# A change to a kernel

A Trainium2 kernel in raw Bass for eight cores. Each change is traced through the code before it is run; then its result is given, and at the end why.

## The inputs

From the reference program:

~~~python
D_MODEL = 1024
BATCH = 16
SEQ = 2048
DEPTH = 2
DEC_BATCH = 128
DEC_SEQ = 8
PAST_LEN = 16384
PAGE_SIZE = 128
N_HEADS = 8
N_KV_HEADS = 2
HEAD_DIM = 64
GQA_GROUP = N_HEADS // N_KV_HEADS
ATTN_WIDTH = N_HEADS * HEAD_DIM
KV_WIDTH = N_KV_HEADS * HEAD_DIM
POOL_WINDOWS = (2, 4, 8, 16)
POOL_WIDTH = D_MODEL - ATTN_WIDTH
POOL_GROUP = POOL_WIDTH // len(POOL_WINDOWS)
POOL_HIST = max(POOL_WINDOWS) - 1
MIX_WIDTH = ATTN_WIDTH + POOL_WIDTH
IN_WIDTH = ATTN_WIDTH + 2 * KV_WIDTH + POOL_WIDTH
WINDOW = 128
BLOCK = WINDOW
ROT_DIM = HEAD_DIM // 4
ROPE_THETA = 500000.0
D_FF = 4 * D_MODEL
N_META = 16
RMS_EPS = 1e-5
kernel_name = "hymba_pool_swa_sink_hybrid_step"
def setup_inputs(seed: int = 0) -> dict:
    key = jax.random.key(seed)
    ks = jax.random.split(key, 17)
    n = lambda k, s, sc=1.0: jax.random.normal(k, s, jnp.float32) * sc
    return {
        "x_prompt": n(ks[0], (BATCH, SEQ, D_MODEL)),
        "x_sample": n(ks[1], (DEC_BATCH, DEC_SEQ, D_MODEL)),
        "cache_k": n(ks[2], (DEPTH, DEC_BATCH, WINDOW, N_KV_HEADS, HEAD_DIM)),
        "cache_v": n(ks[3], (DEPTH, DEC_BATCH, WINDOW, N_KV_HEADS, HEAD_DIM)),
        "state_pool": n(ks[4], (DEPTH, DEC_BATCH, POOL_HIST, POOL_WIDTH)),
        "meta_tokens": n(ks[5], (N_META, D_MODEL)),
        "ln1": 1.0 + n(ks[6], (DEPTH, D_MODEL), 0.02),
        "w_in": n(ks[7], (DEPTH, D_MODEL, IN_WIDTH), D_MODEL ** -0.5),
        "attn_sinks": n(ks[8], (DEPTH, N_HEADS), 0.5),
        "pool_w": n(ks[9], (DEPTH, len(POOL_WINDOWS), POOL_GROUP, POOL_GROUP), POOL_GROUP ** -0.5),
        "pool_scale": 1.0 + n(ks[10], (DEPTH, POOL_WIDTH), 0.1),
        "w_out": n(ks[11], (DEPTH, MIX_WIDTH, D_MODEL), MIX_WIDTH ** -0.5),
        "ln2": 1.0 + n(ks[12], (DEPTH, D_MODEL), 0.02),
        "w_up": n(ks[13], (DEPTH, D_MODEL, D_FF), D_MODEL ** -0.5),
        "w_down": n(ks[14], (DEPTH, D_FF, D_MODEL), D_FF ** -0.5),
        "ln_f": 1.0 + n(ks[15], (D_MODEL,), 0.02),
    }
~~~

## The kernel

This version passes the check below. Parts that the changes do not touch are left out, as marked.

~~~python
import contextlib
import numpy as np
import ml_dtypes
import concourse.bass as bass
import concourse.mybir as mybir
from concourse.bass_utils import run_bass_kernel_spmd
F32 = mybir.dt.float32
BF16 = mybir.dt.bfloat16
AF = mybir.ActivationFunctionType
ALU = mybir.AluOpType
AX = mybir.AxisListType
D = 1024
L = 2
# ... lines 14 to 17 left out
SCALE = 0.125
EPS = 1e-5
# ... lines 20 to 27 left out
class Buf:
    def __init__(self, name):
        self.name = name
        self.writers = []
        self.gen_base = []
        self.readers = []
        self.sem = None
        self.cnt = 0
        self.excl = False
# ... lines 37 to 39 left out
class Sched:
# ... lines 41 to 44 left out
    def op(self, eng, fn, reads=(), writes=(), pwrites=(), dma=0, sembuf=None, cost=None, nbytes=0, after=()):
        o = Op()
        o.eng, o.fn, o.dma, o.ndma, o.sembuf = eng, fn, bool(dma), dma, sembuf
# ... lines 48 to 51 left out
        o.cost = (cost if cost is not None else DEFAULT_COST[eng], nbytes)
# ... lines 53 to 74 left out
        for b in writes:
            b.writers = [o.idx]
            b.gen_base = [o.idx]
            b.readers = []
        for b in pwrites:
            b.writers.append(o.idx)
        return o.idx
# ... lines 82 to 88 stand in the diff
    n = len(ops)
    succ = [[] for _ in range(n)]
    indeg = [0] * n
    for o in ops:
        indeg[o.idx] = len(o.deps)
        for d in o.deps:
            succ[d].append(o.idx)
    ready_t = [0.0] * n
    pend = {e: set() for e in ENGS}
    for o in ops:
# ... lines 99 to 105 stand in the diff
        best = None
        for e in ENGS:
            if not pend[e]:
                continue
            tfree = eng_free[e]
            cand = min((max(tfree, ready_t[i]), ops[i].cls, i) for i in pend[e])
            k2 = (cand[0], cand[2])
            if best is None or k2 < best[0]:
                best = (k2, e)
        (st, idx), e = best
        pend[e].discard(idx)
        o = ops[idx]
# ... lines 118 to 125 stand in the diff
            eng_free[e] = fin
        o.start, o.end = st, fin
        order[e].append(idx)
        done += 1
        for s_ in succ[idx]:
# ... lines 131 to 137 left out
def lower(nc, sched, stack, final_bufs):
# ... lines 139 to 150 left out
    for e in ENGS:
        for idx in order[e]:
# ... lines 153 to 159 left out
            elif o.has_dep:
                key = (o.eng, o.epoch)
                if key not in esem:
                    esem[key] = newsem("e_%s_%d" % key)
# ... lines 164 to 203 left out
    return np.asarray(a, dtype=np.float32).astype(ml_dtypes.bfloat16)
def make_consts():
# ... lines 206 to 220 left out
    for T in range(4):
# ... lines 222 to 231 left out
    for g, w in enumerate(WINS):
        own = ((t - tp >= 0) & (t - tp < w)).astype(np.float32) / w - (tp == t)
# ... lines 234 to 242 left out
        s_, i_ = t // 8, t % 8
        so = ((sp_ == s_) & (i_ - ip_ >= 0) & (i_ - ip_ < w)).astype(np.float32) / w - (tp == t)
        B[12 + g] = so
        for hh in range(2):
# ... lines 247 to 255 left out
    for ti in range(18):
# ... lines 257 to 270 left out
class Banks:
    def __init__(self, free):
        self.free = list(free)
    def take(self, n):
        if len(self.free) < n:
            return None
        got, self.free = self.free[:n], self.free[n:]
        return got
# ... lines 279 to 286 left out
    def give(self, *banks):
        self.free.extend(banks)
def build_program():
    nc = bass.Bass("TRN2", target_bir_lowering=False)
    dt_in = lambda n, s, d=F32: nc.dram_tensor(n, list(s), d, kind="ExternalInput").ap()
# ... lines 292 to 296 left out
    ck = dt_in("ck", [L, 16, 128, 128])
    cv = dt_in("cv", [L, 16, 128, 128])
    stp = dt_in("stp", [L, 16, 15, 512])
    w_in = dt_in("w_in", [L, D, 1280])
    w_out = dt_in("w_out", [L, D, D])
# ... lines 302 to 304 left out
    gbc = dt_in("gbc", [L, 2, 128, D])
    pscale = dt_in("pscale", [128, L * 4])
    sinkb = dt_in("sinkb", [128, L * 8])
    sinkc = dt_in("sinkc", [128, L * 2])
    lnf = dt_in("lnf", [128, D])
    ident_d = dt_in("ident", [128, 128], BF16)
    masks_d = dt_in("masks", [128, 7, 256], BF16)
    bmat_d = dt_in("bmat", [128, 28, 128], BF16)
# ... lines 313 to 326 left out
    S = Sched()
    stack = contextlib.ExitStack()
    allbufs = []
    def sb(name, shape, dt=F32):
        t = stack.enter_context(nc.sbuf_tensor("s_" + name, list(shape), dt))
        b = Buf(name)
        allbufs.append(b)
        return t, b
    def sbn(name, n, shape, dt=F32):
        ts, bs = [], []
        for i in range(n):
            t, b = sb("%s%d" % (name, i), shape, dt)
            ts.append(t)
            bs.append(b)
        return ts, bs
    h_t, h_b = sbn("h", NSLOT, [128, D])
    xn2T_t, _ = sbn("xn2T", 2, [128, 8, 512], BF16)
    xn2T_b = [[Buf("xn2T_%d_%d" % (q, j)) for j in range(4)] for q in range(2)]
# ... lines 345 to 351 stand in the diff
    ident_t, ident_b = sb("ident", [128, 128], BF16)
    masks_t, masks_b = sb("masks", [128, 7, 256], BF16)
    bmat_t, bmat_b = sb("bmat", [128, 28, 128], BF16)
    rope_t, rope_b = sb("rope", [128, 18, 32])
    lnf_t, lnf_b = sb("lnf", [128, D])
    g_t, g_b = sbn("gbc", 2, [128, D])
    pscale_t, pscale_b = sb("pscale", [128, L * 4])
    sinkb_t, sinkb_b = sb("sinkb", [128, L * 8])
    sinkc_t, sinkc_b = sb("sinkc", [128, L * 2])
    eps_t, eps_b = sb("eps", [128, 1])
    xhat_t, xhat_b = sbn("xhat", 2, [128, D], BF16)
    xnT_t, xnT_b = sbn("xnT", 2, [128, 8, 128], BF16)
# ... lines 364 to 371 stand in the diff
    mix_t, mix_b = sbn("mixT", 2, [128, 8, 128], BF16)
    d_t, d_b = sb("dbf", [128, 4, 128], BF16)
    st_t, st_b = sbn("stat", 8, [128, 64])
    st_b2 = [Buf("statb%d" % i) for i in range(8)]
    st_b3 = [Buf("statc%d" % i) for i in range(8)]
    st_g = [[[Buf("statg%d_%d_%d" % (i, g, k)) for k in range(3)] for g in range(2)] for i in range(8)]
# ... lines 378 to 385 stand in the diff
    ps_t = [ps_all[:, i, :] for i in range(8)]
    ps_b = [Buf("ps%d" % i) for i in range(8)]
    for b in ps_b:
        b.excl = True
    UPB, DNB = (0, 1), (2, 3)
    banks = Banks((4, 5, 6, 7))
# ... lines 392 to 404 left out
    def dmas(eng, pairs, reads=(), writes=(), sembuf=None, after=()):
        def fn(e):
            return [e.dma_start(out=o, in_=i) for (o, i) in pairs]
        return S.op(eng, fn, reads=reads, writes=writes, dma=len(pairs), sembuf=sembuf, after=after,
                    cost=(0.1 if eng == "sp" else 1.0) * len(pairs), nbytes=sum(max(_nbytes(o), _nbytes(i)) for (o, i) in pairs))
    def dma(eng, out, in_, reads=(), writes=(), sembuf=None, after=()):
        return dmas(eng, [(out, in_)], reads=reads, writes=writes, sembuf=sembuf, after=after)
    def act(fn, reads, writes, pw=(), cost=None):
        return S.op("act", fn, reads=reads, writes=writes, pwrites=pw, cost=cost)
    def dve(fn, reads, writes, pw=(), cost=None):
        return S.op("dve", fn, reads=reads, writes=writes, pwrites=pw, cost=cost)
    def pe(fn, reads, writes, pw=(), cost=None):
        return S.op("pe", fn, reads=reads, writes=writes, pwrites=pw, cost=cost)
# ... lines 418 to 423 left out
    first_pe = []
    preloaded = set()
    def load_x(l, ti, hs):
        early = [first_pe[-2]] if l == 0 and 2 <= len(first_pe) < 8 else []
        if l == 1:
            dma("sp", h_t[hs][:], hs_d[ti], reads=[hs_db[ti]], writes=[h_b[hs]], sembuf=h_b[hs])
        elif ti == 0:
            dve(lambda e: e.memset(h_t[hs][:], 0.0), [], [h_b[hs]])
            dma("sp", h_t[hs][112:128, :], meta, writes=[h_b[hs]], sembuf=h_b[hs])
        elif ti == 33:
            dma("sp", h_t[hs][:], x_s, writes=[h_b[hs]], sembuf=h_b[hs])
        else:
            seq, r = divmod(ti - 1, 16)
            dma("sp", h_t[hs][:], x_p[seq, r * 128:(r + 1) * 128, :], writes=[h_b[hs]], sembuf=h_b[hs], after=early)
    def load_att_weights(l):
        dma("sp", g_t[0][:], gbc[l, 0], writes=[g_b[0]], sembuf=g_b[0])
        if l == 0:
            dma("pool", win_t[:], w_in[l].rearrange("(k p) n -> p k n", p=128), writes=[win_b], sembuf=win_b)
            dma("pool", pw_t[:], pool_w[l].rearrange("g c e -> c g e"), writes=[pw_b], sembuf=pw_b)
            dma("pool", wout_t[:], w_out[l].rearrange("(k p) n -> p k n", p=128), writes=[wout_b], sembuf=wout_b)
        else:
# ... lines 445 to 451 stand in the diff
        return w_dn[l][p * 512:(p + 1) * 512, :].rearrange("(c p) n -> p c n", p=128)
    converts = [(win_d.rearrange("p (k n) -> p k n", k=8), w_in[1].rearrange("(k p) n -> p k n", p=128), win_db),
                (wout_d.rearrange("p (k n) -> p k n", k=8), w_out[1].rearrange("(k p) n -> p k n", p=128), wout_db)]
    for p_ in range(NPIECE):
        converts.append((up_d[1, p_].rearrange("p (k n) -> p k n", k=8), up_src(1, p_), up_db[1][p_]))
        converts.append((dn_d[1, p_].rearrange("p (c n) -> p c n", c=4), dn_src(1, p_), dn_db[1][p_]))
    n_cvt = [0]
    def convert_next():
# ... lines 460 to 467 left out
        dma("pool", out, in_, writes=[db, cvt_b[i % 2]], sembuf=cvt_b[i % 2], after=[last])
    SEQ_M = [(l, m) for l in range(L) for m in range(len(MACROS[l]))]
    def load_up(gp):
# ... lines 471 to 476 left out
        if l == 0 and m < 2:
            dma("pool", wup_t[s][:], up_src(l, p), writes=[wup_b[s]], sembuf=wup_b[s])
            if m == 1:
                dma("sp", up_d[l, p], flat, reads=[wup_b[s]], writes=[up_db[l][p]], sembuf=wst_b[0][s])
        else:
            dma("pool", flat, up_d[l, p], reads=[up_db[l][p]], writes=[wup_b[s]], sembuf=wup_b[s])
    def load_dn(gp):
# ... lines 484 to 489 left out
        if l == 0 and m < 2:
            dma("pool", wdn_t[s][:], dn_src(l, p), writes=[wdn_b[s]], sembuf=wdn_b[s])
            if m == 1:
                dma("sp", dn_d[l, p], flat, reads=[wdn_b[s]], writes=[dn_db[l][p]], sembuf=wst_b[1][s])
# ... lines 494 to 501 left out
        return dict(kind="prompt", seq=seq, r=r, rope=1 + r, mask=(1 if r == 0 else 0))
# ... lines 503 to 506 left out
    def prev_slot(ti):
        info = tile_info(ti)
# ... lines 509 to 512 left out
    def stat_i(par):
        k = "stat%d" % par
        i = 4 * par + cnt[k] % 4
        cnt[k] += 1
        return i
    def norm_T(hs, gi, dstT, dstT_b, par, bank):
        i = stat_i(par)
        sT, sB = st_t[i], st_b[i]
# ... lines 521 to 533 left out
            return r
        t_op = pe(tr, [xhb, ident_b], [ps_b[bank]], cost=0.45)
        if gi == 0:
            first_pe.append(t_op)
        act(lambda e: e.activation(out=dstT[:, 0:4, :], in_=trps[:, 0:512].rearrange("p (k t) -> p k t", k=4), func=AF.Copy),
# ... lines 539 to 552 stand in the diff
        while True:
            bk = banks.take(1)
            if bk:
# ... lines 556 to 561 stand in the diff
            if len(banks.free) >= 3:
                pair = banks.take_adjacent()
                if pair:
                    break
            yield False
# ... lines 567 to 579 left out
        qk, qkb = qk_t[par], qk_b[par]
# ... lines 581 to 584 left out
        ri = info["rope"]
# ... lines 586 to 596 left out
        if is_out:
# ... lines 598 to 603 left out
            if kind == "prompt":
                sq = info["seq"]
                dmas("sp", [(nkp[l, sq], kvf_t[:, 0:128]), (nvp[l, sq], kvf_t[:, 128:256])], reads=[kvf_b], sembuf=kvf_b)
                dma("sp", npp[l, sq], uf_t[113:128, :], reads=[uf_b], sembuf=uf_b)
            else:
# ... lines 609 to 612 left out
                dmas("sp", pairs, reads=[kvf_b], sembuf=kvf_b)
                dmas("sp", [(nps[l, s_, 7:15, :], uf_t[8 * s_:8 * s_ + 8, :]) for s_ in range(16)], reads=[uf_b], sembuf=uf_b)
        banks.give(bq, bk_, bu)
        yield True
        while True:
            bk = banks.take(2)
            if bk:
                break
            yield False
# ... lines 622 to 647 stand in the diff
        mix, mixb = mix_t[par], mix_b[par]
        hist_t, hist_b = P_t[par][:, 4:8, :].rearrange("p h s -> p (h s)").rearrange("p (a f) -> p a f", a=2), P_bg[par][1]
        kcT_t, kcT_b = PT_t[par][0:64, 4:8, :, :].rearrange("p h f t -> p (h f t)").rearrange("p (j k t) -> p j k t", j=4, k=2), PT_bg[par][1]
        if kind == "sample":
            dmas("pool", [(hist_t[0:120, hh, :], stp[l, 8 * hh:8 * hh + 8].rearrange("s r f -> (s r) f")) for hh in range(2)],
                 writes=[hist_b], sembuf=hist_b)
        while True:
            bk = banks.take(2)
# ... lines 656 to 659 left out
        def poolB(e):
            r = None
            for g in range(4):
                uo = vu_own[:, 128 + g * 128:128 + (g + 1) * 128]
                dst = ps_t[bdT][:, g * 128:(g + 1) * 128]
# ... lines 665 to 695 left out
        asb = a_t[par]
        if kind != "sample":
            ps_slot = prev_slot(ti)
            if ps_slot is None:
                kT_prev, kT_prev_b, vu_prev, vu_prev_b = kT_own, kT_own_b, vu_own, vu_own_b
            else:
                kT_prev, kT_prev_b = kT_t[ps_slot], kT_b[ps_slot]
                vu_prev, vu_prev_b = vu_t[ps_slot], vu_b[ps_slot]
            P, PT = P_t[par], PT_t[par]
# ... lines 705 to 727 stand in the diff
                                                     op0=ALU.mult, op1=ALU.max),
                    [Ba, sinkb_b], [Ba], cost=0.17)
                dve(lambda e: e.tensor_scalar(out=sT[:, 16 + c0:16 + c1], in0=sT[:, 8 + c0:8 + c1], scalar1=-1.0, scalar2=None, op0=ALU.mult),
                    [Ba], [Ba], cost=0.17)
            def st_exp(g, ba, bb_):
                Ba, Bb, Bc = sG[g]
# ... lines 734 to 742 stand in the diff
                dve(lambda e: e.tensor_tensor(out=sT[:, 32 + c0:32 + c1], in0=sinkb_t[:, l * 8 + c0:l * 8 + c1], in1=sT[:, 16 + c0:16 + c1], op=ALU.add),
                    [Ba, sinkb_b], [Bc], cost=0.17)
                act(lambda e: e.activation(out=sT[:, 40 + c0:40 + c1], in_=sT[:, 32 + c0:32 + c1], func=AF.Exp), [Bc], [Bc], cost=0.23)
                dve(lambda e: e.tensor_tensor(out=sT[:, 48 + c0:48 + c1], in0=sT[:, 40 + c0:40 + c1], in1=sT[:, 24 + c0:24 + c1], op=ALU.add), [Bc, Bb], [Bc], cost=0.17)
                dve(lambda e: e.reciprocal(out=sT[:, 56 + c0:56 + c1], in_=sT[:, 48 + c0:48 + c1]), [Bc], [Bc], cost=0.18)
            def st_pt(g, bpt):
                ptps = ps_t[bpt].bitcast(BF16)
# ... lines 750 to 757 left out
                dst = PT[:, g * 4:(g + 1) * 4, :, :].rearrange("p h f t -> p (h f t)")
                if g == 0:
                    act(lambda e: e.activation(out=dst, in_=ptps[:, :], func=AF.Copy), [ps_b[bpt]], [PTg[g]], cost=1.05)
                else:
                    dve(lambda e: e.tensor_copy(out=dst, in_=ptps[:, :]), [ps_b[bpt]], [PTg[g]], cost=0.69)
            def st_pv(g, bpv):
                Bc = sG[g][2]
                def pv(e):
                    r = None
# ... lines 767 to 774 stand in the diff
                                              in0=ps_t[bpv][:, 0:256].rearrange("p (h d) -> p h d", h=4),
                                              in1=bcast_last(sT[:, 56 + g * 4:60 + g * 4], 64), op=ALU.mult), [ps_b[bpv], Bc], [ag[g]], cost=0.42)
            def st_at(g, baT):
                aTps = ps_t[baT].bitcast(BF16)
                def atr(e):
# ... lines 780 to 823 left out
            banks.give(b)
            yield True
            b, = yield from grab(1)
            st_at(1, b)
# ... lines 828 to 927 stand in the diff
                break
            yield False
        for hf, bo in enumerate(bk):
            def oproj(e, hf=hf, bo=bo):
# ... lines 932 to 940 left out
        while True:
            bk = banks.take(1)
# ... lines 943 to 951 left out
    def att_phase(q):
# ... lines 953 to 957 left out
        while nxt < len(tiles) or inflight:
            if nxt < len(tiles) and len(inflight) < 2 and (not inflight or inflight[-1][1] >= LAG):
# ... lines 960 to 964 left out
                par = 1 - inflight[0][2] if inflight else 0
# ... lines 966 to 972 left out
    def mlp_phase(q):
        l, m = SEQ_M[q]
        tiles = MACROS[l][m]
        nt = len(tiles)
        n = nt * 128
        x2, x2b = xn2T_t[q % 2], xn2T_b[q % 2]
        def up(p, fc):
# ... lines 980 to 986 stand in the diff
                    r = e.matmul(ps_t[bk][:, 0:n], lhsT=wup_t[s][:, k, fc * 128:(fc + 1) * 128],
                                 rhs=x2[:, k, 0:n], start=(k == 0), stop=(k == 7))
                return r
            pe(mm, [wup_b[s]] + [x2b[j] for j in range(nt)], [ps_b[bk]], cost=8 * (n / 2400.0 + 0.0025))
            act(lambda e: e.activation(out=r_t[ri][:, 0:n], in_=ps_t[bk][:, 0:n], func=AF.Relu), [ps_b[bk]], [r_b[ri]], cost=0.18 + n / 1210.0)
# ... lines 992 to 1008 left out
        for fc in range(4):
# ... lines 1010 to 1024 left out
    def finish(l, ti):
        hs = slot_of[(l, ti)]
        if l < L - 1:
            dma("sp", hs_d[ti], h_t[hs][:], reads=[h_b[hs]], writes=[hs_db[ti]], sembuf=h_b[hs])
            return
        info = tile_info(ti)
        par = ti % 2
        i = stat_i(par)
        sT, sB = st_t[i], st_b[i]
# ... lines 1034 to 1036 left out
        act(lambda e: e.activation(out=sT[:, 2:3], in_=sT[:, 1:2], func=AF.Exp, scale=-0.5), [sB], [sB], cost=0.21)
        if info["kind"] == "prompt":
            dst = y_p[info["seq"], info["r"] * 128:(info["r"] + 1) * 128, :]
        else:
            dst = y_s
# ... lines 1042 to 1059 stand in the diff
    att_phase(0)
    for q, (l, m) in enumerate(SEQ_M):
        S.epoch = q // 2
        S.cls = 0
        if q + 1 < len(SEQ_M):
# ... lines 1065 to 1068 left out
        S.cls = 1
        mlp_phase(q)
        if q == 4:
            dma("sp", lnf_t[:], lnf, writes=[lnf_b], sembuf=lnf_b, after=[first_pe[-1]])
        if m in (2, 3):
# ... lines 1074 to 1077 left out
            if l == 0:
                S.cls = 2
                dmas("sp", [(nks[la, :, 0:120, :], ck[la, :, 8:128, :]), (nvs[la, :, 0:120, :], cv[la, :, 8:128, :]),
                            (nps[la, :, 0:7, :], stp[la, :, 8:15, :])], sembuf=out_b, after=[last])
# ... lines 1082 to 1086 left out
def kernel(x_prompt, x_sample, cache_k, cache_v, state_pool, meta_tokens, ln1, w_in, attn_sinks,
# ... lines 1088 to 1090 left out
    meta_tokens, ln1, w_in, attn_sinks, pool_w, pool_scale, w_out, ln2, w_up, w_down, ln_f = map(
        f, (meta_tokens, ln1, w_in, attn_sinks, pool_w, pool_scale, w_out, ln2, w_up, w_down, ln_f))
    if "nc" not in _CACHE:
        _CACHE["nc"] = build_program()[0]
        _CACHE["consts"] = make_consts()
# ... lines 1096 to 1103 stand in the diff
    lnfb = np.broadcast_to(ln_f.reshape(1, D), (128, D))
    shared = {
        "meta": meta_tokens, "w_in": w_in, "w_out": w_out, "pool_w": pool_w, "w_up": w_up, "w_dn": w_down,
        "gbc": f(gbc), "pscale": f(psc), "sinkb": f(skb), "sinkc": f(skc), "lnf": f(lnfb),
        "ident": consts["ident"], "masks": consts["masks"], "bmat": consts["bmat"], "rope": consts["rope"],
# ... lines 1109 to 1129 left out
~~~

## The check

Each version is built for the chip and then run in the instruction-level simulator with its race detector on. The run must end, and the outputs must be finite and agree with the reference within bounds. A version can fail by a data race, a semaphore race, a deadlock, NaN or inf, wrong values, a read of memory that it has not written, or a refusal by the build. The simulator fills memory that was never written with NaN and refuses most reads of bytes that still belong to an earlier tile.

## Change 1, to the kernel above

~~~diff
--- before.py
+++ after.py
@@ -82,7 +82,7 @@
 def _skip_edge(od, o):
     return od.eng == "pe" and o.eng == "pe" and not od.dma and not o.dma
 ENGS = ("pe", "act", "dve", "pool", "sp")
-DMA_BW = 300e3
+DMA_BW = {"pool": 330e3, "sp": 200e3, "act": 200e3}
 HOP_LAT = 0.35
 SELF_LAT = 0.06
 def list_schedule(ops):
@@ -99,7 +99,7 @@
         if indeg[o.idx] == 0:
             pend[o.eng].add(o.idx)
     eng_free = {e: 0.0 for e in ENGS}
-    dma_free = 0.0
+    dma_free = {e: 0.0 for e in ENGS}
     order = {e: [] for e in ENGS}
     done = 0
     while done < n:
@@ -118,8 +118,8 @@
         c, nb = o.cost
         if o.dma:
             issue_end = st + c
-            dma_free = max(issue_end, dma_free) + nb / DMA_BW
-            fin = dma_free + 2.0
+            dma_free[e] = max(issue_end, dma_free[e]) + nb / DMA_BW[e]
+            fin = dma_free[e] + 2.0
             eng_free[e] = issue_end
         else:
             fin = st + c
@@ -345,7 +345,7 @@
     wup_t, wup_b = sbn("wup", 2, [128, 8, 512], BF16)
     wdn_t, wdn_b = sbn("wdn", 2, [128, 4, D], BF16)
     aT_t, aT_b = sbn("aT", 2, [128, 4, 512], BF16)
-    r_t, r_b = sbn("relu", 2, [128, 512])
+    r_t, r_b = sbn("relu", 1, [128, 512])
     win_t, win_b = sb("win", [128, 8, 1280], BF16)
     wout_t, wout_b = sb("wout", [128, 8, D], BF16)
     pw_t, pw_b = sb("pw", [128, 4, 128], BF16)
@@ -364,8 +364,10 @@
     qk_t, qk_b = sbn("qk", 2, [128, 640], BF16)
     rt_t, rt_b = sbn("ropet", 2, [128, 10, 16])
     vu_t, vu_b = sbn("vu", 5, [128, 640], BF16)
-    kT_t, kT_b = sbn("kT", 5, [64, 2, 128], BF16)
-    qT_t, qT_b = sbn("qT", 2, [64, 8, 128], BF16)
+    kT_t, kT_b = sbn("kT", 4, [128, 2, 128], BF16)
+    kTs_t, kTs_b = sb("kTs", [64, 2, 128], BF16)
+    qT_t, qT_b = sbn("qT", 2, [128, 4, 128], BF16)
+    qTs_t, qTs_b = sb("qTs", [64, 8, 128], BF16)
     P_t, _ = sbn("P", 2, [128, 8, 256], BF16)
     PT_t, _ = sbn("PT", 2, [128, 8, 2, 128], BF16)
     a_t, _ = sbn("a", 2, [128, 512], BF16)
@@ -378,8 +380,8 @@
     P_bg = [[Buf("Pg%d_%d" % (i, g)) for g in range(2)] for i in range(2)]
     PT_bg = [[Buf("PTg%d_%d" % (i, g)) for g in range(2)] for i in range(2)]
     a_bg = [[Buf("ag%d_%d" % (i, g)) for g in range(2)] for i in range(2)]
-    kc_t, kc_b = sb("kc", [128, 4, 128], BF16)
-    vc_t, vc_b = sb("vc", [128, 4, 128], BF16)
+    kc_t, kc_b = sbn("kc", 2, [128, 4, 128], BF16)
+    vc_t, vc_b = sbn("vc", 2, [128, 4, 128], BF16)
     uf_t, uf_b = sb("uf", [128, 512])
     kvf_t, kvf_b = d_t[:].rearrange("p g t -> p (g t)").bitcast(F32), d_b
     ps_all = stack.enter_context(nc.psum_tensor("ps_all", [128, 8, 512], F32))
@@ -445,7 +447,8 @@
             dma("pool", win_t[:].rearrange("p k n -> p (k n)"), win_d, reads=[win_db], writes=[win_b], sembuf=win_b)
             dma("pool", pw_t[:], pool_w[l].rearrange("g c e -> c g e"), writes=[pw_b], sembuf=pw_b)
             dma("pool", wout_t[:].rearrange("p k n -> p (k n)"), wout_d, reads=[wout_db], writes=[wout_b], sembuf=wout_b)
-        dma("sp", g_t[1][:], gbc[l, 1], writes=[g_b[1]], sembuf=g_b[1])
+        if l:
+            dma("sp", g_t[1][:], gbc[l, 1], writes=[g_b[1]], sembuf=g_b[1])
     def up_src(l, p):
         return w_up[l][:, p * 512:(p + 1) * 512].rearrange("(k p) n -> p k n", p=128)
     def dn_src(l, p):
@@ -539,14 +542,157 @@
             [ps_b[bank]], [], pw=[dstT_b], cost=0.6)
         dve(lambda e: e.tensor_copy(out=dstT[:, 4:8, :], in_=trps[:, 512:1024].rearrange("p (k t) -> p k t", k=4)),
             [ps_b[bank]], [], pw=[dstT_b], cost=0.43)
+    def lend(parent, child):
+        child.writers = sorted(set(parent.writers + parent.readers + parent.gen_base))
+        child.gen_base = list(child.writers)
+        child.readers = []
+    def give_back(parent, children):
+        for c in children:
+            parent.readers.extend(c.writers + c.readers + c.gen_base)
+    def sample_attention(l, par, qT, qTb, kT_own, kT_own_b, vu_own, vu_own_b, kcT_t, kcT_b, mix, mixb):
+        P, PT, asb = P_t[par], PT_t[par], a_t[par]
+        chains = [[None] * 2 for _ in range(4)]
+        own = []
+        for T in range(2):
+            for g in range(2):
+                c = dict(P=Buf("sP%d%d" % (T, g)), PT=Buf("sPT%d%d" % (T, g)), a=Buf("sa%d%d" % (T, g)), st=Buf("sst%d%d" % (T, g)),
+                         st2=Buf("sstb%d%d" % (T, g)), st3=Buf("sstc%d%d" % (T, g)), i=4 * par + 2 * T + g)
+                lend(P_bg[par][0], c["P"])
+                lend(PT_bg[par][0], c["PT"])
+                lend(a_bg[par][T], c["a"])
+                for k in ("st", "st2", "st3"):
+                    c[k].writers = sorted({x for b in stat_bufs(c["i"]) for x in b.writers + b.readers + b.gen_base})
+                    c[k].gen_base = list(c[k].writers)
+                own.append(c)
+                chains[T][g] = chains[T + 2][g] = c
+        def step(T, bk, vc, vcb):
+            G = range(2)
+            ch = chains[T]
+            sT = [st_t[ch[g]["i"]] for g in G]
+            sc = [sinkc_t[:, l * 2 + g:l * 2 + g + 1] for g in G]
+            sv = [ps_t[bk[g]][:, 0:256] for g in G]
+            pv = [ps_t[bk[g]][:, 256:320] for g in G]
+            ptps = [ps_t[bk[g]][:, 320:448].bitcast(BF16) for g in G]
+            aTs = [ps_t[bk[g]][:, 448:512].bitcast(BF16) for g in G]
+            pb = [ps_b[bk[g]] for g in G]
+            slot = [(T % 2) * 2 + g for g in G]
+            acol = [(T % 2) * 256 + g * 64 for g in G]
+            for g in G:
+                def sscores(e, g=g, T=T, bank=bk[g]):
+                    r = None
+                    for j_ in range(4):
+                        s_ = 4 * T + j_
+                        lt = qT[:].rearrange("p h t -> p (h t)")[:, (g * 16 + s_) * 32:(g * 16 + s_ + 1) * 32]
+                        e.matmul(ps_t[bank][32 * j_:32 * j_ + 32, 0:128], lhsT=lt, rhs=kcT_t[:, j_, g, :], start=True, stop=True,
+                                 tile_position=(0, 32 * j_))
+                        r = e.matmul(ps_t[bank][32 * j_:32 * j_ + 32, 128:256], lhsT=lt, rhs=kT_own[:, g, :], start=True, stop=True,
+                                     tile_position=(0, 32 * j_))
+                    return r
+                pe(sscores, [qTb, kcT_b, kT_own_b], [pb[g]], cost=0.5)
+            for g in G:
+                b1 = ch[g]["st"]
+                dve(lambda e, g=g, T=T: e.tensor_tensor(out=sv[g], in0=sv[g], in1=masks_t[:, 3 + T, :], op=ALU.add), [pb[g], masks_b], [pb[g]], cost=0.35)
+                dve(lambda e, g=g: e.tensor_reduce(out=sT[g][:, 0:1], in_=sv[g], axis=AX.X, op=ALU.max), [pb[g]], [b1], cost=0.35)
+                dve(lambda e, g=g: e.scalar_tensor_tensor(out=sT[g][:, 1:2], in0=sT[g][:, 0:1], scalar=SCALE, in1=sc[g], op0=ALU.mult, op1=ALU.max),
+                    [b1, sinkc_b], [b1], cost=0.17)
+                dve(lambda e, g=g: e.tensor_scalar(out=sT[g][:, 2:3], in0=sT[g][:, 1:2], scalar1=-1.0, scalar2=None, op0=ALU.mult), [b1], [b1], cost=0.17)
+            for g in G:
+                b1, b2, b3 = ch[g]["st"], ch[g]["st2"], ch[g]["st3"]
+                act(lambda e, g=g: e.activation(out=P[:, slot[g], :], in_=sv[g], func=AF.Exp, bias=sT[g][:, 2:3], scale=SCALE, accum_out=sT[g][:, 3:4]),
+                    [pb[g], b1], [b2, ch[g]["P"]], cost=0.68)
+                dve(lambda e, g=g: e.tensor_tensor(out=sT[g][:, 4:5], in0=sc[g], in1=sT[g][:, 2:3], op=ALU.add), [b1, sinkc_b], [b3], cost=0.17)
+                act(lambda e, g=g: e.activation(out=sT[g][:, 5:6], in_=sT[g][:, 4:5], func=AF.Exp), [b3], [b3], cost=0.22)
+                dve(lambda e, g=g: e.tensor_tensor(out=sT[g][:, 6:7], in0=sT[g][:, 5:6], in1=sT[g][:, 3:4], op=ALU.add), [b3, b2], [b3], cost=0.17)
+                dve(lambda e, g=g: e.reciprocal(out=sT[g][:, 7:8], in_=sT[g][:, 6:7]), [b3], [b3], cost=0.17)
+            for g in G:
+                def sptr(e, g=g):
+                    e.transpose(out=ptps[g][:, 0:128], in_=P[:, slot[g], 0:128], identity=ident_t[:])
+                    return e.transpose(out=ptps[g][:, 128:256], in_=P[:, slot[g], 128:256], identity=ident_t[:])
+                pe(sptr, [ch[g]["P"], ident_b], [pb[g]], cost=0.2)
+            for g in G:
+                act(lambda e, g=g: e.activation(out=PT[:, slot[g], :, :].rearrange("p f t -> p (f t)"), in_=ptps[g], func=AF.Copy), [pb[g]], [ch[g]["PT"]], cost=0.39)
+            for g in G:
+                def spv(e, g=g, vc=vc, bank=bk[g]):
+                    r = None
+                    for j_ in range(4):
+                        dst = ps_t[bank][32 * j_:32 * j_ + 32, 256:320]
+                        e.matmul(dst, lhsT=PT[:, slot[g], 0, 32 * j_:32 * j_ + 32], rhs=vc[:, j_, g * 64:(g + 1) * 64], start=True, stop=False,
+                                 tile_position=(0, 32 * j_))
+                        r = e.matmul(dst, lhsT=PT[:, slot[g], 1, 32 * j_:32 * j_ + 32], rhs=vu_own[:, g * 64:(g + 1) * 64], start=False, stop=True,
+                                     tile_position=(0, 32 * j_))
+                    return r
+                pe(spv, [ch[g]["PT"], vcb, vu_own_b], [pb[g]], cost=0.4)
+            for g in G:
+                dve(lambda e, g=g: e.tensor_scalar(out=asb[:, acol[g]:acol[g] + 64], in0=pv[g], scalar1=sT[g][:, 7:8], scalar2=None, op0=ALU.mult),
+                    [pb[g], ch[g]["st3"]], [ch[g]["a"]], cost=0.17)
+            for g in G:
+                def satr(e, g=g):
+                    return e.transpose(out=aTs[g][g * 64:g * 64 + 64, 0:128], in_=asb[:, acol[g]:acol[g] + 64], identity=ident_t[:],
+                                       tile_position=(0, 64 * g))
+                pe(satr, [ch[g]["a"], ident_b], [pb[g]], cost=0.2)
+            for g in G:
+                p0 = g * 64
+                src = aTs[g][p0:p0 + 64, 0:128].rearrange("p (j h i) -> p h j i", j=4, h=4)
+                dst = mix[p0:p0 + 64, 0:4, 32 * T:32 * T + 32].rearrange("p h (j i) -> p h j i", j=4)
+                if g == 0:
+                    act(lambda e, src=src, dst=dst: e.activation(out=dst, in_=src, func=AF.Copy), [pb[g]], [], pw=[mixb], cost=0.3)
+                else:
+                    dve(lambda e, src=src, dst=dst: e.tensor_copy(out=dst, in_=src), [pb[g]], [], pw=[mixb], cost=0.25)
+        for T in range(4):
+            kc, kcb, vc, vcb = kc_t[T % 2], kc_b[T % 2], vc_t[T % 2], vc_b[T % 2]
+            dma("pool", kc[:], ck[l, 4 * T:4 * T + 4].rearrange("s k f -> k s f"), writes=[kcb], sembuf=kcb)
+            dma("pool", vc[:], cv[l, 4 * T:4 * T + 4].rearrange("s k f -> k s f"), writes=[vcb], sembuf=vcb)
+            while True:
+                bk = banks.take(1)
+                if bk:
+                    break
+                yield False
+            bkc = bk[0]
+            kcTps = ps_t[bkc][:].bitcast(BF16)
+            def kctr(e, kcTps=kcTps, kc=kc):
+                r = None
+                for j_ in range(4):
+                    for kv in range(2):
+                        c = (j_ * 2 + kv) * 128
+                        r = e.transpose(out=kcTps[0:64, c:c + 128], in_=kc[:, j_, kv * 64:(kv + 1) * 64], identity=ident_t[:])
+                return r
+            pe(kctr, [kcb, ident_b], [ps_b[bkc]], cost=0.5)
+            act(lambda e, kcTps=kcTps: e.activation(out=kcT_t.rearrange("p j k t -> p (j k t)"), in_=kcTps[0:64, :], func=AF.Copy),
+                [ps_b[bkc]], [kcT_b], cost=1.05)
+            banks.give(bkc)
+            yield True
+            while True:
+                bk = banks.take(2)
+                if bk:
+                    break
+                yield False
+            step(T, bk, vc, vcb)
+            banks.give(*bk)
+            yield True
+        give_back(P_bg[par][0], [c["P"] for c in own])
+        give_back(PT_bg[par][0], [c["PT"] for c in own])
+        for T in range(2):
+            give_back(a_bg[par][T], [c["a"] for c in own[2 * T:2 * T + 2]])
+        for c in own:
+            for b in stat_bufs(c["i"]):
+                give_back(b, [c["st"], c["st2"], c["st3"]])
+    def stat_bufs(i):
+        return [st_b[i], st_b2[i], st_b3[i]] + [st_g[i][g][k] for g in range(2) for k in range(3)]
     score_lock = [None]
+    def load_rest():
+        dma("sp", masks_t[:], masks_d, writes=[masks_b], after=[first_pe[0]], sembuf=masks_b)
+        dma("sp", bmat_t[:], bmat_d, writes=[bmat_b], after=[first_pe[0]], sembuf=bmat_b)
+        dma("sp", pscale_t[:], pscale, writes=[pscale_b], after=[first_pe[0]], sembuf=pscale_b)
+        dma("sp", sinkb_t[:], sinkb, writes=[sinkb_b], after=[first_pe[0]], sembuf=sinkb_b)
+        dma("sp", sinkc_t[:], sinkc, writes=[sinkc_b], after=[first_pe[0]], sembuf=sinkc_b)
+        dma("sp", g_t[1][:], gbc[0, 1], writes=[g_b[1]], after=[first_pe[0]], sembuf=g_b[1])
     def att_tile(l, ti, hs, par, q, j):
         info = tile_info(ti)
         kind = info["kind"]
         kv_only = kind == "meta" and l == L - 1
         rs_ = ring_slot(ti) if kind != "sample" else 4
         vu_own, vu_own_b = vu_t[rs_], vu_b[rs_]
-        kT_own, kT_own_b = kT_t[rs_], kT_b[rs_]
+        kT_own, kT_own_b = (kT_t[rs_], kT_b[rs_]) if kind != "sample" else (kTs_t, kTs_b)
         xnT, xnTb = xnT_t[par], xnT_b[par]
         if l or ti not in preloaded:
             load_x(l, ti, hs)
@@ -556,6 +702,8 @@
                 break
             yield False
         norm_T(hs, 0, xnT, xnTb, par, bk[0])
+        if l == 0 and ti == 0:
+            load_rest()
         banks.give(*bk)
         yield True
         while True:
@@ -622,26 +770,38 @@
         bqT, bkT = bk
         qTps = ps_t[bqT][:].bitcast(BF16)
         kTps = ps_t[bkT][:].bitcast(BF16)
+        sample = kind == "sample"
         def qktr(e):
             r = None
-            if not kv_only:
+            if sample:
                 for hh in range(8):
                     r = e.transpose(out=qTps[0:64, hh * 128:(hh + 1) * 128], in_=qk[:, hh * 64:(hh + 1) * 64], identity=ident_t[:])
-            for kv in range(2):
-                r = e.transpose(out=kTps[0:64, kv * 128:(kv + 1) * 128], in_=qk[:, 512 + kv * 64:512 + (kv + 1) * 64], identity=ident_t[:])
-            return r
-        pe(qktr, [qkb, ident_b], [ps_b[bqT], ps_b[bkT]], cost=0.56)
-        qT, qTb = qT_t[par], qT_b[par]
-        dve(lambda e: e.tensor_copy(out=kT_own[:].rearrange("p h t -> p (h t)"), in_=kTps[0:64, 0:256]), [ps_b[bkT]], [kT_own_b], cost=0.3)
+                for kv in range(2):
+                    r = e.transpose(out=kTps[0:64, kv * 128:(kv + 1) * 128], in_=qk[:, 512 + kv * 64:512 + (kv + 1) * 64], identity=ident_t[:])
+                return r
+            if not kv_only:
+                for c in range(4):
+                    r = e.transpose(out=qTps[:, c * 128:(c + 1) * 128], in_=qk[:, c * 128:(c + 1) * 128], identity=ident_t[:])
+            return e.transpose(out=kTps[:, 0:128], in_=qk[:, 512:640], identity=ident_t[:])
+        pe(qktr, [qkb, ident_b], [ps_b[bqT], ps_b[bkT]], cost=0.56 if sample else 0.3)
+        if sample:
+            qT, qTb = qTs_t, qTs_b
+            dve(lambda e: e.tensor_copy(out=kT_own[:].rearrange("p h t -> p (h t)"), in_=kTps[0:64, 0:256]), [ps_b[bkT]], [kT_own_b], cost=0.3)
+        else:
+            qT, qTb = qT_t[par], qT_b[par]
+            for hh in range(2):
+                p0 = hh * 64
+                dve(lambda e, hh=hh, p0=p0: e.tensor_copy(out=kT_own[p0:p0 + 64, hh, :], in_=kTps[p0:p0 + 64, 0:128]),
+                    [ps_b[bkT]], [], pw=[kT_own_b], cost=0.2)
         if kv_only:
             banks.give(bqT, bkT)
             yield True
             return
         if kind != "sample":
-            act(lambda e: e.activation(out=qT[:].rearrange("p h t -> p (h t)"), in_=qTps[0:64, :], func=AF.Copy), [ps_b[bqT]], [qTb], cost=1.03)
+            act(lambda e: e.activation(out=qT[:].rearrange("p c t -> p (c t)"), in_=qTps[:, 0:512], func=AF.Copy), [ps_b[bqT]], [qTb], cost=0.6)
         else:
             for g in range(2):
-                src = qTps[0:64, g * 512:(g + 1) * 512].rearrange("p (h s i) -> p h s i", h=4, s=16)
+                src = qTps[0:64, :].rearrange("p (h g s i) -> p g h s i", h=4, g=2, s=16)[:, g]
                 dst = qT[:].rearrange("p h t -> p (h t)")[:, g * 512:(g + 1) * 512].rearrange("p (s h i) -> p h s i", s=16, h=4)
                 dve(lambda e, src=src, dst=dst: e.tensor_copy(out=dst, in_=src), [ps_b[bqT]], [qTb], cost=0.6)
         banks.give(bqT, bkT)
@@ -705,23 +865,23 @@
             Pg, PTg, ag = P_bg[par], PT_bg[par], a_bg[par]
             si = stat_i(par)
             sT, sG = st_t[si], st_g[si]
-            mask2d = masks_t[:, info["mask"], :]
+            mask3d = masks_t[:, info["mask"], :].rearrange("p (s k) -> p s k", s=2)
+            mask4d = mask3d.unsqueeze(2).to_broadcast([128, 2, 2, 128])
             def st_scores(g, ba, bb_):
                 Ba = sG[g][0]
                 def scores(e):
                     r = None
-                    for h4 in range(4):
-                        bank = ps_t[ba] if h4 < 2 else ps_t[bb_]
-                        o = (h4 % 2) * 256
-                        e.matmul(bank[:, o:o + 128], lhsT=qT[:, g * 4 + h4, :], rhs=kT_prev[:, g, :], start=True, stop=False)
-                        e.matmul(bank[:, o + 128:o + 256], lhsT=qT[:, g * 4 + h4, :], rhs=kT_own[:, g, :], start=False, stop=False)
-                        r = e.matmul(bank[:, o:o + 256], lhsT=ident_t[:], rhs=mask2d, start=False, stop=True)
+                    for pr, bk in ((0, ba), (1, bb_)):
+                        lhs = qT[:, g * 2 + pr, :]
+                        e.matmul(ps_t[bk][:].rearrange("p (s h k) -> p s h k", s=2, h=2), lhsT=ident_t[:], rhs=mask4d, start=True, stop=False)
+                        e.matmul(ps_t[bk][:, 0:256], lhsT=lhs, rhs=kT_prev[:].rearrange("p h k -> p (h k)"), start=False, stop=False)
+                        r = e.matmul(ps_t[bk][:, 256:512], lhsT=lhs, rhs=kT_own[:].rearrange("p h k -> p (h k)"), start=False, stop=True)
                     return r
-                pe(scores, [qTb, kT_prev_b, kT_own_b, ident_b, masks_b], [ps_b[ba], ps_b[bb_]], cost=1.75)
+                pe(scores, [qTb, kT_prev_b, kT_own_b, ident_b, masks_b], [ps_b[ba], ps_b[bb_]], cost=0.88)
                 for hf, bk in ((0, ba), (1, bb_)):
-                    v3 = ps_t[bk][:].rearrange("p (h s) -> p h s", h=2)
+                    v4 = ps_t[bk][:].rearrange("p (s h k) -> p h s k", s=2, h=2)
                     cc0 = g * 4 + hf * 2
-                    dve(lambda e, v3=v3, cc0=cc0: e.tensor_reduce(out=sT[:, cc0:cc0 + 2], in_=v3, axis=AX.X, op=ALU.max),
+                    dve(lambda e, v4=v4, cc0=cc0: e.tensor_reduce(out=sT[:, cc0:cc0 + 2], in_=v4, axis=AX.XY, op=ALU.max),
                         [ps_b[bk]], [], pw=[Ba], cost=0.69)
                 c0, c1 = g * 4, g * 4 + 4
                 dve(lambda e: e.scalar_tensor_tensor(out=sT[:, 8 + c0:8 + c1], in0=sT[:, c0:c1], scalar=SCALE, in1=sinkb_t[:, l * 8 + c0:l * 8 + c1],
@@ -734,9 +894,9 @@
                 c0, c1 = g * 4, g * 4 + 4
                 for h4 in range(4):
                     bk = ba if h4 < 2 else bb_
-                    o = (h4 % 2) * 256
                     hh = g * 4 + h4
-                    act(lambda e, bk=bk, o=o, hh=hh: e.activation(out=P[:, hh, :], in_=ps_t[bk][:, o:o + 256], func=AF.Exp,
+                    v3 = ps_t[bk][:].rearrange("p (s h k) -> p h s k", s=2, h=2)[:, h4 % 2]
+                    act(lambda e, v3=v3, hh=hh: e.activation(out=P[:, hh, :].rearrange("p (s k) -> p s k", s=2), in_=v3, func=AF.Exp,
                                                                    bias=sT[:, 16 + hh:17 + hh], scale=SCALE,
                                                                    accum_out=sT[:, 24 + hh:25 + hh]),
                         [ps_b[bk], Ba], [], pw=[Pg[g], Bb], cost=0.62)
@@ -767,8 +927,8 @@
                     for h4 in range(4):
                         hh = g * 4 + h4
                         dst = ps_t[bpv][:, h4 * 64:(h4 + 1) * 64]
-                        e.matmul(dst, lhsT=PT[:, hh, 0, :], rhs=vu_prev[:, g * 64:(g + 1) * 64], start=True, stop=False)
-                        r = e.matmul(dst, lhsT=PT[:, hh, 1, :], rhs=vu_own[:, g * 64:(g + 1) * 64], start=False, stop=True)
+                        e.matmul(dst, lhsT=PT[:, hh, 0, :], rhs=vu_prev[:, (hh % 2) * 64:(hh % 2 + 1) * 64], start=True, stop=False)
+                        r = e.matmul(dst, lhsT=PT[:, hh, 1, :], rhs=vu_own[:, (hh % 2) * 64:(hh % 2 + 1) * 64], start=False, stop=True)
                     return r
                 pe(pv, [PTg[g], vu_prev_b, vu_own_b], [ps_b[bpv]], cost=0.25)
                 dve(lambda e: e.tensor_tensor(out=asb[:, g * 256:(g + 1) * 256].rearrange("p (h d) -> p h d", h=4),
@@ -828,100 +988,7 @@
             banks.give(b)
             yield True
         else:
-            for T in range(4):
-                dma("pool", kc_t[:], ck[l, 4 * T:4 * T + 4].rearrange("s k f -> k s f"), writes=[kc_b], sembuf=kc_b)
-                dma("pool", vc_t[:], cv[l, 4 * T:4 * T + 4].rearrange("s k f -> k s f"), writes=[vc_b], sembuf=vc_b)
-                while True:
-                    bk = banks.take(1)
-                    if bk:
-                        break
-                    yield False
-                bkc = bk[0]
-                kcTps = ps_t[bkc][:].bitcast(BF16)
-                def kctr(e, kcTps=kcTps):
-                    r = None
-                    for j_ in range(4):
-                        for kv in range(2):
-                            c = (j_ * 2 + kv) * 128
-                            r = e.transpose(out=kcTps[0:64, c:c + 128], in_=kc_t[:, j_, kv * 64:(kv + 1) * 64], identity=ident_t[:])
-                    return r
-                pe(kctr, [kc_b, ident_b], [ps_b[bkc]], cost=0.5)
-                act(lambda e, kcTps=kcTps: e.activation(out=kcT_t.rearrange("p j k t -> p (j k t)"), in_=kcTps[0:64, :], func=AF.Copy),
-                    [ps_b[bkc]], [kcT_b], cost=1.05)
-                banks.give(bkc)
-                yield True
-                for g in range(2):
-                    while True:
-                        bk = banks.take(3)
-                        if bk:
-                            break
-                        yield False
-                    sbk, bpt, bsv = bk
-                    si = stat_i(par)
-                    sT, sB, sB2, sB3 = st_t[si], st_b[si], st_b2[si], st_b3[si]
-                    P, Pb = P_t[par], P_bg[par][0]
-                    PT, PTb = PT_t[par], PT_bg[par][0]
-                    def sscores(e, T=T, g=g, sbk=sbk):
-                        r = None
-                        for j_ in range(4):
-                            s = 4 * T + j_
-                            lt = qT[:].rearrange("p h t -> p (h t)")[:, (g * 16 + s) * 32:(g * 16 + s + 1) * 32]
-                            e.matmul(ps_t[sbk][32 * j_:32 * j_ + 32, 0:128], lhsT=lt, rhs=kcT_t[:, j_, g, :], start=True, stop=True,
-                                     tile_position=(0, 32 * j_))
-                            r = e.matmul(ps_t[sbk][32 * j_:32 * j_ + 32, 128:256], lhsT=lt, rhs=kT_own[:, g, :], start=True, stop=True,
-                                         tile_position=(0, 32 * j_))
-                        return r
-                    pe(sscores, [qTb, kcT_b, kT_own_b], [ps_b[sbk]], cost=0.5)
-                    sv = ps_t[sbk][:, 0:256]
-                    dve(lambda e, sv=sv, T=T: e.tensor_tensor(out=sv, in0=sv, in1=masks_t[:, 3 + T, :], op=ALU.add),
-                        [ps_b[sbk], masks_b], [ps_b[sbk]])
-                    dve(lambda e, sv=sv, sT=sT: e.tensor_reduce(out=sT[:, 0:1], in_=sv, axis=AX.X, op=ALU.max), [ps_b[sbk]], [sB])
-                    sc = sinkc_t[:, l * 2 + g:l * 2 + g + 1]
-                    dve(lambda e, sT=sT, sc=sc: e.scalar_tensor_tensor(out=sT[:, 1:2], in0=sT[:, 0:1], scalar=SCALE, in1=sc,
-                                                                       op0=ALU.mult, op1=ALU.max), [sB, sinkc_b], [sB])
-                    dve(lambda e, sT=sT: e.tensor_scalar(out=sT[:, 2:3], in0=sT[:, 1:2], scalar1=-1.0, scalar2=None, op0=ALU.mult), [sB], [sB])
-                    act(lambda e, sv=sv, sT=sT, P=P, g=g: e.activation(out=P[:, g, :], in_=sv, func=AF.Exp, bias=sT[:, 2:3], scale=SCALE,
-                                                                       accum_out=sT[:, 3:4]), [ps_b[sbk], sB], [sB2], pw=[Pb])
-                    dve(lambda e, sT=sT, sc=sc: e.tensor_tensor(out=sT[:, 4:5], in0=sc, in1=sT[:, 2:3], op=ALU.add), [sB, sinkc_b], [sB3])
-                    act(lambda e, sT=sT: e.activation(out=sT[:, 5:6], in_=sT[:, 4:5], func=AF.Exp), [sB3], [sB3])
-                    dve(lambda e, sT=sT: e.tensor_tensor(out=sT[:, 6:7], in0=sT[:, 5:6], in1=sT[:, 3:4], op=ALU.add), [sB3, sB2], [sB3])
-                    dve(lambda e, sT=sT: e.reciprocal(out=sT[:, 7:8], in_=sT[:, 6:7]), [sB3], [sB3])
-                    ptps = ps_t[bpt][:].bitcast(BF16)
-                    def sptr(e, P=P, ptps=ptps, g=g):
-                        e.transpose(out=ptps[:, 0:128], in_=P[:, g, 0:128], identity=ident_t[:])
-                        return e.transpose(out=ptps[:, 128:256], in_=P[:, g, 128:256], identity=ident_t[:])
-                    pe(sptr, [Pb, ident_b], [ps_b[bpt]], cost=0.2)
-                    act(lambda e, PT=PT, ptps=ptps, g=g: e.activation(out=PT[:, g, :, :].rearrange("p f t -> p (f t)"), in_=ptps[:, 0:256], func=AF.Copy),
-                        [ps_b[bpt]], [], pw=[PTb])
-                    def spv(e, PT=PT, g=g, bsv=bsv):
-                        r = None
-                        for j_ in range(4):
-                            dst = ps_t[bsv][32 * j_:32 * j_ + 32, 0:64]
-                            e.matmul(dst, lhsT=PT[:, g, 0, 32 * j_:32 * j_ + 32], rhs=vc_t[:, j_, g * 64:(g + 1) * 64], start=True, stop=False,
-                                     tile_position=(0, 32 * j_))
-                            r = e.matmul(dst, lhsT=PT[:, g, 1, 32 * j_:32 * j_ + 32], rhs=vu_own[:, g * 64:(g + 1) * 64], start=False, stop=True,
-                                         tile_position=(0, 32 * j_))
-                        return r
-                    pe(spv, [PTb, vc_b, vu_own_b], [ps_b[bsv]], cost=0.4)
-                    asbb = a_bg[par][0]
-                    dve(lambda e, sT=sT, g=g, bsv=bsv: e.tensor_scalar(out=asb[:, g * 64:(g + 1) * 64], in0=ps_t[bsv][:, 0:64], scalar1=sT[:, 7:8], scalar2=None, op0=ALU.mult),
-                        [ps_b[bsv], sB3], [], pw=[asbb])
-                    aTs = ps_t[bpt][:].bitcast(BF16)
-                    def satr(e, aTs=aTs, g=g):
-                        e.transpose(out=aTs[0:64, 0:128], in_=asb[:, g * 64:(g + 1) * 64], identity=ident_t[:])
-                        return e.transpose(out=aTs[64:128, 0:128], in_=asb[:, g * 64:(g + 1) * 64], identity=ident_t[:], tile_position=(0, 64))
-                    pe(satr, [asbb, ident_b], [ps_b[bpt]], cost=0.2)
-                    for h4 in range(4):
-                        p0 = 0 if h4 % 2 == 0 else 64
-                        c = g * 2 + h4 // 2
-                        src = aTs[p0:p0 + 64, 0:128].rearrange("p (j h i) -> p j h i", j=4, h=4)[:, :, h4, :]
-                        dst = mix[p0:p0 + 64, c, 32 * T:32 * T + 32].rearrange("p (j i) -> p j i", j=4)
-                        if h4 < 2:
-                            act(lambda e, src=src, dst=dst: e.activation(out=dst, in_=src, func=AF.Copy), [ps_b[bpt]], [], pw=[mixb], cost=0.25)
-                        else:
-                            dve(lambda e, src=src, dst=dst: e.tensor_copy(out=dst, in_=src), [ps_b[bpt]], [], pw=[mixb], cost=0.2)
-                    banks.give(sbk, bpt, bsv)
-                    yield True
+            yield from sample_attention(l, par, qT, qTb, kT_own, kT_own_b, vu_own, vu_own_b, kcT_t, kcT_b, mix, mixb)
         while True:
             bk = banks.take(2)
             if bk:
@@ -980,7 +1047,7 @@
             gp = q * NPIECE + p
             s, bk = gp % 2, UPB[fc % 2]
             aT, aTb = aT_t[gp % 2], aT_b[gp % 2]
-            ri = fc % 2
+            ri = 0
             def mm(e):
                 r = None
                 for k in range(8):
@@ -1042,18 +1109,15 @@
         dve(lambda e: e.scalar_tensor_tensor(out=h_t[hs][:], in0=h_t[hs][:], scalar=sT[:, 2:3], in1=lnf_t[:], op0=ALU.mult, op1=ALU.mult),
             [h_b[hs], sB, lnf_b], [h_b[hs]], cost=1.29)
         dma("sp", dst, h_t[hs][:], reads=[h_b[hs]], sembuf=h_b[hs])
+    load_x(0, 0, 0)
     dma("sp", ident_t[:], ident_d, writes=[ident_b], sembuf=ident_b)
-    dve(lambda e: e.memset(eps_t[:], EPS), [], [eps_b])
-    load_x(0, 0, 0)
-    load_att_weights(0)
     load_x(0, 1, 1)
     preloaded.update((0, 1))
+    load_att_weights(0)
     dma("sp", rope_t[:], rope_d, writes=[rope_b], sembuf=rope_b)
-    dma("sp", masks_t[:], masks_d, writes=[masks_b], sembuf=masks_b)
-    dma("sp", bmat_t[:], bmat_d, writes=[bmat_b], sembuf=bmat_b)
-    dma("sp", pscale_t[:], pscale, writes=[pscale_b], sembuf=pscale_b)
-    dma("sp", sinkb_t[:], sinkb, writes=[sinkb_b], sembuf=sinkb_b)
-    dma("sp", sinkc_t[:], sinkc, writes=[sinkc_b], sembuf=sinkc_b)
+    dve(lambda e: e.memset(eps_t[:], EPS), [], [eps_b])
+    for i in range(4):
+        dve(lambda e, i=i: e.memset(kT_t[i][:].rearrange("p h k -> p (h k)"), 0.0), [], [kT_b[i]])
     for gp in range(2):
         load_up(gp)
         load_dn(gp)
@@ -1096,8 +1160,12 @@
     nc = _CACHE["nc"]
     consts = _CACHE["consts"]
     gbc = np.broadcast_to(np.stack([ln1, ln2], 1).reshape(L, 2, 1, D), (L, 2, 128, D))
+    heads = np.array([g * 4 + c for c in range(4) for g in range(2)])
+    hcols = (heads[:, None] * 64 + np.arange(64)[None, :]).reshape(-1)
+    w_in = f(np.concatenate([w_in[:, :, hcols], w_in[:, :, 512:]], 2))
+    w_out = f(np.concatenate([w_out[:, hcols, :], w_out[:, 512:, :]], 1))
     psc = pool_scale.reshape(L, 4, 128).transpose(2, 0, 1).reshape(128, L * 4)
-    skb = np.broadcast_to(attn_sinks.reshape(1, L * 8), (128, L * 8))
+    skb = np.broadcast_to(attn_sinks[:, heads].reshape(1, L * 8), (128, L * 8))
     rows = np.arange(128)
     h4 = (rows // 8) % 4
     skc = np.stack([attn_sinks[l, kv * 4 + h4] for l in range(L) for kv in range(2)], axis=1)
~~~

### Trace

1. The hunks, in order.
   - `DMA_BW` becomes a dict and `dma_free` is kept per engine.
   - `relu` drops from 2 buffers to 1, with `ri = 0`.
   - `kT` goes from 5×[64,2,128] to 4×[128,2,128], plus `kTs`. `qT` becomes [128,4,128], plus `qTs`.
   - `kc`/`vc` are doubled.
   - The `g_t[1]` load for layer 0 and the masks, bmat, pscale and sink loads move into `load_rest`.
   - New helpers `lend`, `give_back`, `sample_attention` and `stat_bufs`.
   - Q/K transposes are 128 wide for prompt tiles, and kT is written in two partial writes.
   - Scores use a mask matmul over 512 columns and zero-padded K. Reduce and exp use new views. PV picks V by `hh % 2`.
   - The old sample loop is removed.
   - The prologue is reordered, with four kT memsets.
   - On the host, `w_in`, `w_out` and `sinkb` are permuted by head.

2. Cost model. `(st, idx), e = best` defines `e`. DMAs are issued on pool and sp, and the dict has pool, sp and act, so there is no missing key. The model only changes the order, and the order still follows `deps`.

3. Space per partition. relu gives −2048 B. kT was 5×512 = 2560 and is now 4×512 + 512 = 2560. qT was 2×2048 = 4096 and is now 2×1024 + 2048 = 4096. kc/vc add 2×1024 = +2048. The net change is 0 B.

4. relu. The activation writes `[r_b[0]]` as a full write, so the next one depends on the recorded accesses of the same Buf. This costs overlap only. The consumer's lines are left out, but they index by `ri`.

5. Does every row of the padded kT have a writer before the first matmul? The memset covers all 128 partitions × 256 columns of slots 0 to 3, with `[kT_b[i]]`. Then `kT_own[p0:p0+64, hh, :]` fills rows 0–63 of block 0 and rows 64–127 of block 1. The other halves stay zero for the whole run, since nothing else writes them. Sample tiles use `kTs` instead of slot 4. `ring_slot` is left out; vu has five slots and index 4 is the sample's, which matches rings 0..3.

6. kT is now only partially written after the memset. Could a later generation overwrite it under a reader? The pwrite dependency lines are left out. `dstT_b` in `norm_T` is likewise only ever pwritten (`pw=[dstT_b]`) and is refilled each tile, so the mechanism has to order a pwrite after earlier readers. Each kT slot is read between generations, by its own scores, or by the next tile when meta is kv-only. The two writes of one generation touch disjoint bytes.

7. Head mapping. `heads` = 0,4,1,5,2,6,3,7, so position p has KV head p % 2. Chunk c of qT holds position 2c on rows 0–63 and 2c+1 on rows 64–127. Against the padded K, columns 0–127 give position 2c with kv0 and columns 128–255 give 2c+1 with kv1. With g=1, pr=1 the chunk is 3, positions 6 and 7, that is heads 3 and 7. PV takes `vu[(hh%2)*64]`. The sinks use `attn_sinks[:, heads]`, and the `w_out` rows use the same `hcols`. All agree. RoPE is the same for each head, and the K and V columns are not moved.

8. Score bank. `mask4d` is [128, s=2, h=2 (step 0), k=128], 512 columns, into (s h k), with start=True over the bank. Then prev adds at 0:256 and own at 256:512. By the Trainium skill's PSUM page, the first matmul clears the bank's bits and sets those of all its columns, so both later ones add. Mask block s=0 goes to prev and s=1 to own, as before. Only the last matmul has stop=True and it covers 256:512. Does 0:256 stay open? The skill states that `last_mm` has no observable effect, so the values are complete. The readers wait for the `pe` op, whose last instruction completes in order.

9. Reduce and exp. `p h s k` with AX.XY leaves [128,2]. For h4=3 the exp reads `[:, 1]` of bank bb_ as [128, s, k] and writes P's 256 columns in (s k) order, which the transposes then split at 128. The accumulator sums both halves.

10. Sample Q. Position (h g) = 2h+g is original head 4g+h. `[:, g]` picks h, s, i, and the destination is (s h i) within block g. Partition 32j+8h+i therefore carries head 4g+h, which matches the unpermuted `sinkc`. At the output `dst = mix[p0:p0+64, 0:4, ...]`, chunk h at partition 64g is position 2h+g. Correct.

11. Sample PSUM. One bank holds scores at 0:256, pv at 256:320, P transposes at 320:448 (256 bf16) and the a transpose at 448:512 (128 bf16), all disjoint. Could a start flag spoil a running sum? Each quadrant's spv pair is start=True immediately followed by start=False, with no other start on that quadrant between them. Every engine step names `pb[g]`, an exclusive Buf, so PE, ACT and DVE take turns in the bank.

12. Lending. Chains T=0,1 use P and PT slots 0..3, covered by parent `[0]`. kcT and hist sit in slots 4:8 under parent `[1]`, which is not lent. `acol` for T%2=1 is 256 and 320, inside a group 1, lent from `a_bg[par][1]`. Stats 4·par+0..3 take accesses from all nine Bufs of each index. Chains T+2 reuse the same children, so their writes follow the earlier readers.

13. Could another tile touch the parents while they are lent? In-flight tiles have opposite `par`. `finish` uses `ti % 2`, but it is called outside `att_phase`. `give_back` then adds all child accesses to the parents' readers before the tile goes on, so later writers see them.

14. kc/vc. T=2 rewrites slot 0 under the same Buf that kctr and spv of T=0 read, and each slot has its own DMA semaphore. kcT is fully rewritten each T under `kcT_b`, after the sscores read. Closures take `kc`, `vc` and `bank` as defaults, and `step` has fresh locals per call.

15. Prologue. Do masks, bmat, sinks or `g_t[1]` get read before `load_rest` is recorded? It runs in tile 0's first step, right after `norm_T` appends `first_pe[0]`. All those readers come later in that tile or in later tiles. `eps` is recorded before `att_phase(0)`. No cycle appears, because the first PE transpose needs only xhat and ident, and xhat's norm needs `g_t[0]` at most before gi=1.

16. Banks. The sample step takes 2 instead of 3 of the four banks and gives them back. No hold-and-wait is added, because `bkc` is returned before the next take.

17. Nothing found leads to a failure. The riskiest new access is the score read over a zero-padded kT that is now only partially written. It is closed by the four memsets on `kT_b[i]` and `pw=[kT_own_b]`. What is left is the unprinted pwrite rule and the single stop flag over half a bank. The forecast is a pass.

Verdict before the run: it passes the check (chance of passing: 80 in 100).

### Result

The version passed the check. It also gave the right result on a Trainium2 chip.

## Why change 1 passed

A near version failed with a data race:

~~~text
PsumBankConflict: PSUM bank conflict (core 0): Activation READ(ps_all) and the earlier DVE READ(ps_all) both use PSUM bank 5, partitions 0-31, and nothing orders them: the earlier instruction is DVE instruction #460 and engine Activation is only synchronized with DVE instructions through #456.
Prior Instruction I-27349 : DVE TensorReduce out=[dt.float32@s_stat6_set:[[64, 128], [1, 1]]] in=[dt.float32@ps_all_set+2560:[[4096, 128], [1, 256]]] op=AluOpType.max axis=AxisListType.X  update:S[e_dve_1]++1
[cut]
~~~

From that version to this one:

~~~diff
--- before.py
+++ after.py
@@ -566,32 +566,5 @@
                 own.append(c)
                 chains[T][g] = chains[T + 2][g] = c
-        for T in range(4):
-            kc, kcb, vc, vcb = kc_t[T % 2], kc_b[T % 2], vc_t[T % 2], vc_b[T % 2]
-            dma("pool", kc[:], ck[l, 4 * T:4 * T + 4].rearrange("s k f -> k s f"), writes=[kcb], sembuf=kcb)
-            dma("pool", vc[:], cv[l, 4 * T:4 * T + 4].rearrange("s k f -> k s f"), writes=[vcb], sembuf=vcb)
-            while True:
-                bk = banks.take(1)
-                if bk:
-                    break
-                yield False
-            bkc = bk[0]
-            kcTps = ps_t[bkc][:].bitcast(BF16)
-            def kctr(e, kcTps=kcTps, kc=kc):
-                r = None
-                for j_ in range(4):
-                    for kv in range(2):
-                        c = (j_ * 2 + kv) * 128
-                        r = e.transpose(out=kcTps[0:64, c:c + 128], in_=kc[:, j_, kv * 64:(kv + 1) * 64], identity=ident_t[:])
-                return r
-            pe(kctr, [kcb, ident_b], [ps_b[bkc]], cost=0.5)
-            act(lambda e, kcTps=kcTps: e.activation(out=kcT_t.rearrange("p j k t -> p (j k t)"), in_=kcTps[0:64, :], func=AF.Copy),
-                [ps_b[bkc]], [kcT_b], cost=1.05)
-            banks.give(bkc)
-            yield True
-            while True:
-                bk = banks.take(2)
-                if bk:
-                    break
-                yield False
+        def step(T, bk, vc, vcb):
             G = range(2)
             ch = chains[T]
@@ -666,4 +639,33 @@
                 else:
                     dve(lambda e, src=src, dst=dst: e.tensor_copy(out=dst, in_=src), [pb[g]], [], pw=[mixb], cost=0.25)
+        for T in range(4):
+            kc, kcb, vc, vcb = kc_t[T % 2], kc_b[T % 2], vc_t[T % 2], vc_b[T % 2]
+            dma("pool", kc[:], ck[l, 4 * T:4 * T + 4].rearrange("s k f -> k s f"), writes=[kcb], sembuf=kcb)
+            dma("pool", vc[:], cv[l, 4 * T:4 * T + 4].rearrange("s k f -> k s f"), writes=[vcb], sembuf=vcb)
+            while True:
+                bk = banks.take(1)
+                if bk:
+                    break
+                yield False
+            bkc = bk[0]
+            kcTps = ps_t[bkc][:].bitcast(BF16)
+            def kctr(e, kcTps=kcTps, kc=kc):
+                r = None
+                for j_ in range(4):
+                    for kv in range(2):
+                        c = (j_ * 2 + kv) * 128
+                        r = e.transpose(out=kcTps[0:64, c:c + 128], in_=kc[:, j_, kv * 64:(kv + 1) * 64], identity=ident_t[:])
+                return r
+            pe(kctr, [kcb, ident_b], [ps_b[bkc]], cost=0.5)
+            act(lambda e, kcTps=kcTps: e.activation(out=kcT_t.rearrange("p j k t -> p (j k t)"), in_=kcTps[0:64, :], func=AF.Copy),
+                [ps_b[bkc]], [kcT_b], cost=1.05)
+            banks.give(bkc)
+            yield True
+            while True:
+                bk = banks.take(2)
+                if bk:
+                    break
+                yield False
+            step(T, bk, vc, vcb)
             banks.give(*bk)
             yield True
~~~

The easiest place to break is the set of lambdas in `sample_attention` that run only when the program is emitted. `in_=sv[g]`, `sT[g][:, 0:1]`, `ptps[g]` and `in0=pv[g]` bind only `g` as a default. The lists are looked up when the lambda runs. The line that keeps them right is `def step(T, bk, vc, vcb):`, called as `step(T, bk, vc, vcb)`. Each call has its own `bk`, `sv`, `sT`, `slot` and `acol`.

In the near version the same statements stood inside `for T in range(4):` of the generator. All four passes shared one set of names, so every deferred lambda that looks up these lists saw those of T=3. The dependencies had been recorded at once, from that pass's `pb[g]` and `ch[g]["st"]`. Instructions thus touched banks that they had not declared.

The message fits: `ps_all_set+2560` is 5×512, bank 5. `s_stat6` is `4 * par + 2 * T + g` with par 1, T 1, g 0, a chain shared by T=1 and T=3. Which pass recorded #460, and which Activation read met it, is not printed; likely an `Exp` or `Copy` of this block. The deciding rules are Python's late binding, from the code, and that two engines in one bank and quadrant must be ordered, reads included, from the message and the Trainium skill's PSUM page.

The trace in hindsight. The forecast was right. Step 14 decided it, with "`step` has fresh locals per call", but in one clause that does not name the lambdas over `sv`, `sT`, `ptps` and `pv`. Step 17 put the riskiest access at the padded kT instead; the near run shows the closures were one. Step 4 (the relu consumer), step 5 (`ring_slot`), step 6 (the pwrite rule) and step 13 ("called outside `att_phase`") rested on left-out lines. The pass settles for this checker the two doubts kept in step 17, the pwrite rule and the single stop flag, and the chip run gave right values.

To carry over. When a loop body that records deferred lambdas is moved or rewritten, list each name that a lambda reads but does not bind as a default, and check that it still holds that pass's value when the lambda runs, since the dependencies were recorded from the earlier value.
